# A change to a kernel

A Trainium2 kernel in raw Bass. Each change is traced through the code before it is run; then its result is given, and at the end why.

## The inputs

From the reference program:

~~~python
D_MODEL = 1024
BATCH = 1
SEQ = 512
DEPTH = 1
CHUNK = 64
HEAD_DIM = 64
N_HEADS_FOX = 8
N_HEADS_CHUNK = 8
WIDTH_FOX = N_HEADS_FOX * HEAD_DIM
WIDTH_CHUNK = N_HEADS_CHUNK * HEAD_DIM
LEFT_CHUNKS = 8
BAND_CHUNKS = LEFT_CHUNKS + 1
REL_CLIP = 128
Q_BLOCK = 128
D_FF = 2816
CONV_WIDTH = 3
LN_EPS = 1e-5
N_MOD = 6
PROJ_SIZES = (WIDTH_FOX, WIDTH_FOX, WIDTH_FOX, N_HEADS_FOX,
              WIDTH_CHUNK, WIDTH_CHUNK, WIDTH_CHUNK, D_MODEL, D_MODEL)
PROJ_COLS = sum(PROJ_SIZES)
DEPTH_2 = 2
N_MIXERS = 2
N_META = 16
N_HEADS = 16
QK_NOPE_DIM = 64
QK_ROPE_DIM = 32
QK_HEAD_DIM = QK_NOPE_DIM + QK_ROPE_DIM
V_HEAD_DIM = 64
Q_LORA_RANK = 384
KV_LORA_RANK = 256
ROPE_THETA = 10000.0
POOL_WINDOWS = (2, 4, 8, 16)
N_POOL_GROUPS = len(POOL_WINDOWS)
POOL_GROUP_DIM = D_MODEL // N_POOL_GROUPS
NORM_EPS = 1e-6
N_MLA_LAYERS = len(range(0, DEPTH_2, N_MIXERS))
N_POOL_LAYERS = DEPTH_2 - N_MLA_LAYERS
_drawn_inputs = setup_inputs
def setup_inputs(seed=0):
    out = dict(first_inputs(seed))
    for name, value in second_inputs(seed + 1).items():
        if name != "x":
            out[name + "_2"] = value
    return out
def setup_inputs(seed=0):
    import zlib
    import numpy as np
    out = dict(_drawn_inputs(seed))
    spreads = {}
    factors = {'rel_bias': 2.98, 'conv_b': 5.038, 'b_ada': 2.886, 'ffn_conv_b_2': 5.217}
    for name, (base, spread) in spreads.items():
        noise = np.random.default_rng([zlib.crc32(name.encode()), seed]).standard_normal(out[name].shape)
        drawn = base * np.exp(spread * noise) if base else spread * noise
        out[name] = __import__('jax').numpy.asarray(drawn.astype(out[name].dtype))
    for name, factor in factors.items():
        out[name] = (out[name] * factor).astype(out[name].dtype)
    return out
~~~

## The kernel

This version passes the check below. Parts that the changes do not touch are left out, as marked.

~~~python
from contextlib import ExitStack
import concourse.bass as bass
from concourse import mybir
P = 128
D = 1024
KD = D // P
S1 = 512
META = 16
S2 = S1 + META
H1 = 8
H2 = 16
FF = 2816
KF = FF // P
QB = 128
RQ, RKV = 384, 256
NOPE, ROPE = 64, 32
# ... lines 17 to 19 left out
BLK = 1024
C_PAD = P - META
SHIFT = 16
RING = 4
# ... lines 24 to 37 left out
BLK0, _n = {}, 0
for _name, _b, _t in STAGES:
    BLK0[_name] = _n
# ... lines 41 to 43 left out
BATCH = {
# ... lines 45 to 52 left out
NB = {name: b for name, b, _ in STAGES}
FULL0, FREE0, _f, _u = {}, {}, 0, [0, 0, 0, 0]
TAILS = {"wo": (1, 4), "down_b": (1, 4), "pool": (0, 8), "down_c": (1, 4)}
# ... lines 56 to 59 left out
TAIL_N = {name: j for j, name in enumerate(TAILS)}
TAIL0 = {name: sum(n for _, n in list(TAILS.values())[:j]) for name, j in TAIL_N.items()}
def tiles_in(name, k, before=None):
    return sum(1 for n, _, p in BATCH[name][:before] for j in range(n) if (p + j) % 4 == k)
# ... lines 64 to 76 left out
ATT = {"mla": (TILES2, KEYS2, S2, H2 // 2, 256)}
# ... lines 78 to 84 left out
COL2 = 512 - HALF2
HALVES = ((0, HALF2), (HALF2, S2))
FIRST = {"up_c": META - 2, "down_c": META}
POOL_TILES = (((0, META), (META, P), (META + P, P)), ((HALF2, P), (HALF2 + P, P)))
BAND = P + 16
# ... lines 90 to 102 left out
def program(nc, xT, meta, stream, ada, vecs, consts, rel, rope, yT):
    with ExitStack() as ctx:
        def sb(name, cols, dt=F32):
            return ctx.enter_context(nc.sbuf_tensor(name, [P, cols], dt))
        def region(*tensors):
            with ExitStack() as over:
                return [over.enter_context(nc.sbuf_tensor(n, [P, c], dt)) for n, c, dt in tensors]
        def sem(name):
            return ctx.enter_context(nc.semaphore(name))
        X = sb("X", KD * S2)
        (PT_hi, PT_lo) = region(("PT_hi", 2 * 4 * 256, F32R), ("PT_lo", 2 * 4 * 256, F32R))
        w_raw = sb("w_raw", RING * BLK)
        w_hi = sb("w_hi", RING * BLK, F32R)
        w_lo = sb("w_lo", RING * BLK, F32R)
        (work_r,) = region(("work_r", 4 * S2, F32R))
        work = sb("work", 4 * S2)
# ... lines 119 to 123 left out
        ones = sb("ones", P)
# ... lines 125 to 130 left out
        (lnw_r,) = region(("lnw_r", 2 * 8 * KD + WIDE1, F32R))
        lnw = sb("lnw", 2 * 8 * KD + WIDE1)
        lnc = sb("lnc", 2 * 8 + 2 + 2 * KD)
        st = sb("st", 2 * 32)
        (m_out,) = region(("m_out", KD * S2, F32))
        v_raw2, kr, v2_hi, v2_lo = region(("v_raw2", 5 * D, F32), ("kr", S2, F32), ("v2_hi", 2 * 5 * P, F32R),
                                          ("v2_lo", 2 * 5 * P, F32R))
        (_, sqx) = region(("over_H_hi", KD * S2, F32), ("sqx", KD * S2, F32))
        H_hi = sb("H_hi", KD * S2, F32R)
        H_lo = sb("H_lo", KD * S2, F32R)
        (_, QK, XC, ada_w, ada_acc) = region(
            ("shift", SHIFT, F32), ("QK", 16 * S1, F32), ("XC", KD * S2, F32), ("ada_w", KD * D, F32),
            ("ada_acc", D, F32))
        (_, _, V_hi, V_lo, rel_raw, rel_hi, rel_lo, q_hi, q_lo, k_hi, k_lo, sel_bf, F_bf, F_tmp) = region(
            ("shift_", SHIFT, F32), ("over_QK", 16 * S1, F32), ("V_hi", 4 * D, F32R), ("V_lo", 4 * D, F32R),
            ("rel_raw", 2 * 256, F32), ("rel_hi", 2 * 2 * 256, F32R), ("rel_lo", 2 * 2 * 256, F32R),
            ("q_hi", S1, F32R), ("q_lo", S1, F32R), ("k_hi", 2 * S1, F32R), ("k_lo", 2 * S1, F32R),
            ("sel_bf", 8 * P, BF16), ("F_bf", S1, BF16), ("F_tmp", S1, BF16))
# ... lines 149 to 151 left out
        mid_hi, mid_lo = region(("mid_hi", KF * S2, F32R), ("mid_lo", KF * S2, F32R))
        (Q2, K2, c_hi, c_lo, cos_t, sin_t) = region(
            ("Q2", H2 * S2, F32), ("K2", KD * S2, F32), ("c_hi", 5 * S2 + C_PAD, F32R),
            ("c_lo", 5 * S2 + C_PAD, F32R), ("cos_t", S2, F32), ("sin_t", S2, F32))
        (_, _, PT2_hi, PT2_lo, _, q2_hi, q2_lo, k2_hi, k2_lo) = region(
            ("over_Q2", H2 * S2, F32), ("over_K2", KD * S2, F32), ("PT2_hi", 4 * S2, F32R), ("PT2_lo", 4 * S2, F32R),
# ... lines 158 to 165 stand in the diff
        w_used = sem("w_used")
        full = sem("full")
        free = [sem(f"free{i}") for i in range(4)]
# ... lines 169 to 202 left out
        tail_ok, sqm_ok, sum_ok = halves("tail_ok"), halves("sqm_ok"), halves("sum_ok")
        mo_a = sem("mo_a")
        ln2_ok, r02_ok, rs2_ok = halves("ln2_ok"), halves("r02_ok"), halves("rs2_ok")
        wm_ok, xh_ok, sqx_ok = halves("wm_ok"), halves("xh_ok"), halves("sqx_ok")
        th_ok, hi_ok, hh_ok = halves("th_ok"), halves("hi_ok"), halves("hh_ok")
        band_ok, zt_ok, zh_ok, zl_ok = (sem(x) for x in ("band_ok", "zt_ok", "zh_ok", "zl_ok"))
# ... lines 209 to 219 left out
        def hf(t, k, s, name=None):
            a, b = half(s, name)
            return t[:, k * S2 + a:k * S2 + b]
        def psum_half(k, s, name=None):
            a, b = half(s, name)
            return PS[:, k, COL2 + a:COL2 + b]
# ... lines 226 to 261 left out
        def wait_tail1(eng, name, s, m):
            l = NORMS1[name]
            if s == 0 or m < 3:
                eng.wait_ge(tl1_ok, 7 * l + 4 * s + m + 1)
            else:
                eng.wait_ge(w_used, BLK0[name] + 2 * NB[name] + RING)
        def wait_y1(eng, name, s, k):
            if k < 4:
                wait_out(eng, name, 0, k, 0)
            elif s == 0:
                eng.wait_ge(y1_a, 4 * NORMS1[name] + k - 3)
# ... lines 273 to 286 stand in the diff
        def zcol(s, j):
            return st[:, 32 * s + 4 * j:32 * s + 4 * j + len(POOL_TILES[s])]
        def zroot(i):
            s, j = (0, i) if i < 3 else (1, i - 3)
            return zcol(s, 4)[:, j:j + 1]
        def v1(name, i):
            c = VEC[name]
            if isinstance(i, int):
                return vec[:, c + i:c + i + 1]
            return vec[:, ds(i + c, 1)]
        def wtile(t, slot, kk, m, cols=4):
# ... lines 298 to 305 left out
        def wait_tile(eng, name, bi, i, g=0):
            n, end, _ = BATCH[name][bi]
            if i == n - 1:
                eng.wait_ge(w_used, g * NB[name] + (BLK0[name] + end + 1 + RING))
# ... lines 310 to 313 left out
        def wait_out(eng, name, bi, i, g=0):
            eng.wait_ge(free[(BATCH[name][bi][2] + i) % 4], free_before(name, bi, i, g) + 2)
        def wait_half(eng, name, s, i):
            j, m = TAIL0[name], i % 4
            if s == 0:
                eng.wait_ge(tail_ok[0], j + i + 1)
            elif name == "pool":
                eng.wait_ge(tail_ok[1], 6 + i + 1)
            elif m < 3:
                eng.wait_ge(tail_ok[1], {"wo": 0, "down_b": 3, "down_c": 14}[name] + m + 1)
            else:
                eng.wait_ge(w_used, BLK0[name] + 2 * NB[name] + RING)
        def wait_half_out(eng, name, s, i):
            if s == 0:
                eng.wait_ge(mo_a, TAIL0[name] + i + 1)
            else:
                bi, g = (i // 4, 0) if name == "pool" else (0, 1)
                wait_out(eng, name, bi, i % 4, g)
# ... lines 332 to 336 left out
            def done(self, ins):
                ins.then_inc(self.s, 1)
                self.k += 1
            def wait(self, back=0):
                n = self.base + self.k - back
                self.eng.wait_ge(self.s, n if self.g is None else self.g * self.per + n)
# ... lines 343 to 347 left out
        def over_pairs(eng, pairs, U, step, chain=None, per=0):
# ... lines 349 to 473 left out
        def _(pe):
# ... lines 475 to 487 left out
            def begin(name, batch, i, g):
                pe.wait_ge(free[(BATCH[name][batch][2] + i) % 4], free_before(name, batch, i, g) + 1)
# ... lines 490 to 752 left out
            def w_ready(n):
                pe.wait_ge(w_lo_ok, n + 1 + RING)
# ... lines 755 to 852 left out
            def head1(name, before, x, cuts=None):
# ... lines 854 to 859 left out
                for s in range(2):
# ... lines 861 to 866 left out
                    for b in range(4):
                        last = half_block(name, b, s, 2, 2 * b, x, b == 0, b == 3,
                                          begin_tile=begin_tile if b == 0 else None, told=3 * (s == 1 and b == 3),
                                          teller=full, h_wait=h_wait, cuts=None if cuts is None else [cuts[s]],
                                          aside=None if s else (lambda m: beside(b, m)))
# ... lines 872 to 876 left out
            def bank_free(name, slot, s):
                wait_half_out(pe, name, s, TAILS[name][1] - 4 + slot)
            def sum_squares(name, s):
                j, n = TAIL_N[name], TAILS[name][1]
                bank_free(name, 0, s)
                if n == 4:
                    pe.wait_ge(sum4_ok, (1, 2, None, 3)[j])
                    pe.matmul(psum_half(0, s, name), ones[:, :], hf(RS, 0, s, name), start=True, stop=False)
                for m in range(n):
                    pe.wait_ge(sqm_ok[s], TAIL0[name] + m + 1)
                    last = pe.matmul(psum_half(0, s, name), ones[:, :], hf(work if n == 4 else sqx, m, s, name),
                                     start=n == 8 and m == 0, stop=m == n - 1)
                last.then_inc(sum_ok[s], 1)
            def sum_x_squares(name, s):
                bank_free(name, 1, s)
                for k in range(KD):
                    pe.wait_ge(sqx_ok[s], TAIL_N[name] * KD + k + 1)
                    last = pe.matmul(psum_half(1, s), ones[:, :], hf(sqx, k, s), start=k == 0, stop=k == KD - 1)
                last.then_inc(sum_ok[s], 1)
            def tail(name, x, rows):
                nb = NB[name]
                n0 = BLK0[name] + nb
                r0 = sum(rows[:nb - 4])
                if nb > 4:
                    done = 0
                    for b in range(nb - 4):
                        slot = (n0 + b) % RING
                        w_ready(n0 + b)
                        for m in range(4):
                            if b == 0:
                                begin(name, 0, m, 1)
                            for k in range(rows[b]):
                                xh, xl = x(done + k)
                                last = mm3(PS[:, m, :], wtile(w_hi, slot, k, m), wtile(w_lo, slot, k, m), xh, xl,
                                           spans(S2, name), b == 0 and k == 0, False)
                        last.then_inc(w_used, 1)
                        done += rows[b]
                for s in range(2):
                    done = r0
                    for b in range(nb - 4, nb):
# ... lines 917 to 928 stand in the diff
                        if s == 0:
                            bank_free(before, m, 0)
                        else:
                            begin(name, 0, m, 0)
                    def h_wait(k):
                        pe.wait_ge(hh_ok[s], h_base + k + 1)
                    last = half_block(name, b, s, 2, 2 * b, hx(S2), b == 0, b == 3,
                                      begin_tile=begin_tile if b == 0 else None, told=3 * (s == 1 and b == 3),
                                      teller=full, h_wait=h_wait)
                    if s == 0 and b == 2:
# ... lines 939 to 1013 stand in the diff
                pe.wait_ge(midl_ok, 1 + k + 1)
            def hx1(k):
                return H_hi[:, k * S2 + META:(k + 1) * S2], H_lo[:, k * S2 + META:(k + 1) * S2]
# ... lines 1017 to 1032 left out
            for g in range(2):
                for b in range(4):
# ... lines 1035 to 1038 left out
                    pe.wait_ge(w_lo_ok, g * 4 + (BLK0["uq"] + b + 1 + RING))
# ... lines 1040 to 1063 left out
            for b in range(2):
                slot = (BLK0["uv"] + b) % RING
                pe.wait_ge(w_lo_ok, BLK0["uv"] + b + 1 + RING)
                for t in range(5):
                    begin("uv", b, t, 0)
                    t0 = KEYS2[t][0]
# ... lines 1070 to 1077 left out
                last.then_inc(w_used, 1)
            for k in range(4):
                pe.wait_ge(free[k], FREE0["wo"][k] + 1)
# ... lines 1081 to 1090 left out
            tail("wo", ox2, (2,) * 4)
            sum_x_squares("wo", 0)
            sum_squares("wo", 1)
            head("up_b", "wo", 0, 0)
# ... lines 1095 to 1110 stand in the diff
        def _(gp):
            gp.sem_inc(w_lo_ok, RING)
            def lower(n, slot):
                gp.wait_ge(w_hi_ok, n + 1)
                o = slice(slot * BLK, (slot + 1) * BLK)
                gp.tensor_tensor(w_lo[:, o], w_raw[:, o], w_hi[:, o].bitcast(F32), ALU.subtract)\
                  .then_inc(w_lo_ok, 1)
            def lower_pieces(name):
                for n in range(BLK0[name], BLK0[name] + RING):
                    gp.wait_ge(w_hi_ok, n + 1)
                    for j in range(4):
                        o = slice(n % RING * BLK + j * 256, n % RING * BLK + (j + 1) * 256)
                        ins = gp.tensor_tensor(w_lo[:, o], w_raw[:, o], w_hi[:, o].bitcast(F32), ALU.subtract)
                    ins.then_inc(w_lo_ok, 1)
# ... lines 1125 to 1161 left out
            def lower_doubled(n):
# ... lines 1163 to 1165 left out
                for i, ((lo, _), (_, raw), (hi, _)) in enumerate(parts):
                    ins = gp.tensor_tensor(lo, raw, hi.bitcast(F32), ALU.subtract)
# ... lines 1168 to 1190 left out
            for par, rows in enumerate(TURNED):
# ... lines 1192 to 1195 left out
                gp.wait_ge(rope_lo, par + 1)
            lower_blocks(BLK0["wo"], BLK0["wo"] + 2)
            gp.wait_ge(w_lo_ok, BLK0["wo"] + 2 + RING)
            split_head2(0, 0, 0, 2)
            gp.wait_ge(stg_lo, 2)
# ... lines 1201 to 1207 left out
            def lower_one(name, b):
                lower(BLK0[name] + b, (BLK0[name] + b) % RING)
            def add_x(name, s):
                j = TAIL_N[name]
                for k in range(KD):
                    gp.wait_ge(wm_ok[s], j * KD + k + 1)
                    x = hf(X, k, s, name)
                    gp.tensor_tensor(x, x, hf(work, k % 2, s, name), ALU.add).then_inc(xh_ok[s], 1)
            lower_blocks(BLK0["wo"] + RING, BLK0["up_b"])
            add_x("wo", 0)
            for b in range(3):
# ... lines 1219 to 1232 stand in the diff
            add_x("down_c", 1)
        @block.scalar
        def _(act_):
            cnt_ = {"sq": 0, "xc": 0, "ln": 0, "t": 0, "four": 0}
            chain = Chain(act_, act)
            act_.sem_inc(p_ok, 2)
            def log_and_exp():
                act_.preload_act_table_set("natural_log_exp_and_others")
            def copy(out, in_, scale=1.0):
                return act_.activation(out, in_, ACT.Copy, scale=scale)
            def upper(name, b, g=0):
                n = BLK0[name] + b
                slot = n % RING
                per = NB[name]
                act_.wait_ge(w_in[slot], g * (16 * per // RING) + 16 * (n // RING + 1))
                act_.wait_ge(w_used, g * per + (n + 1))
                if isinstance(g, int) and BLK0["uq"] <= n + g * per < BLK0["uk"]:
                    for i, ((out, _), (_, raw)) in enumerate(zip(doubled(w_hi, n, slot), doubled(w_raw, n, slot))):
                        ins = copy(out, raw)
                        if i == 3:
                            ins.then_inc(w_hi_ok, 1)
                else:
                    o = slice(slot * BLK, (slot + 1) * BLK)
                    copy(w_hi[:, o], w_raw[:, o]).then_inc(w_hi_ok, 1)
# ... lines 1257 to 1272 left out
            def norm(n, T, eps, src, ready, mean=False):
# ... lines 1274 to 1276 left out
                for k in range(n):
# ... lines 1278 to 1284 left out
                    act_.activation(ht(work, k % bufs, T), src(k), ACT.Square).then_inc(n_sq, 1)
                    cnt_["sq"] += 1
                deviation(n, T, eps)
            def deviation(n, T, eps, bank=0, t=None):
# ... lines 1289 to 1291 left out
                act_.activation(ln, psumT(bank, T), ACT.Ln, bias=v1("eps", eps), scale=1.0 / (n * P)).then_inc(n_ln, 1)
                act_.wait_ge(n_ln, cnt_["ln"])
                act_.activation(r0, ln, ACT.Exp, scale=-0.5).then_inc(n_r0, 1)
            def take_first(name):
                if name == "down_b":
                    act_.wait_ge(band_ok, 1)
                cnt_["four"] += 1
                def take(_):
                    for m in range(4):
                        wait_tile(act_, name, 0, m)
                        tile = full_row(m_out, m, name)
                        copy(tile, PS[:, m, COL2 + FIRST.get(name, 0):COL2 + S2]).then_inc(out_sem(name, 0, m), 1)
# ... lines 1304 to 1306 left out
                        act_.activation(full_row(work, m, name), tile, ACT.Square).then_inc(sq4_ok, 1)
                stage(name, 0, take)
            def last_uppers(name):
                for b in range(RING, NB[name]):
# ... lines 1311 to 1330 stand in the diff
                                scale=1.0 / D).then_inc(ln2_ok[s], 1)
                act_.wait_ge(ln2_ok[s], c)
                act_.activation(hf(work, 3, s, name), hf(work, 2, s, name), ACT.Exp, scale=-0.5)\
                    .then_inc(r02_ok[s], 1)
            def square_x(name, s, tiles=range(KD)):
                for k in tiles:
                    act_.wait_ge(xh_ok[s], TAIL_N[name] * KD + k + 1)
                    act_.activation(hf(sqx, k, s), hf(X, k, s), ACT.Square).then_inc(sqx_ok[s], 1)
# ... lines 1339 to 1376 stand in the diff
                    act_.wait_ge(t_ok, cnt_["t"])
                    if scale is not None:
                        w = ht(work, k % 2, T)
                        chain.done(act_.activation(w, w, ACT.Identity, bias=mod[:, shift * 8 + k:shift * 8 + k + 1],
                                                   scale=modp[:, scale * 8 + k:scale * 8 + k + 1]))
                        chain.wait()
                    copy(hi(k), ht(work, k % 2, T)).then_inc(t_hi, 1)
            def round_q1(p, i):
                if p:
                    act_.wait_ge(s1_full, NQ1 * (p - 1) + i + 1)
                copy(q_hi[:, i * QB:(i + 1) * QB], q_raw1(p, i)).then_inc(qh_ok, 1)
            def round_k1(p):
                if p >= 2:
                    act_.wait_ge(s1_full, NQ1 * (p - 1))
                copy(k_part1(k_hi, p), k_raw1(p)).then_inc(kh_ok, 1)
# ... lines 1392 to 1402 left out
            def attention1():
# ... lines 1404 to 1418 left out
                def take_out(p):
                    for par in range(2):
                        act_.wait_ge(pv1_done, 4 * p + 2 + par + 1)
                        copy(o_part1(p, par, 0), o_psum1(par)).then_inc(o1_hi, 1)
# ... lines 1423 to 1476 left out
                def take_out(p):
                    act_.wait_ge(pv_done, p * 4 + 6)
                    copy(OK_hi[:, ds(p * S2 + SHIFT, S2)], PS[:, 3, 256:256 + S2]).then_inc(o_hi, 1)
# ... lines 1480 to 1680 left out
            def take_uq(g, bi, j):
# ... lines 1682 to 1684 left out
                act_.activation(Q2[PLAIN[j], o:o + S2], PS[PLAIN[j], m, COL2:COL2 + S2], ACT.Copy,
                                scale=(NOPE + ROPE) ** -0.5).then_inc(q_ok, 1)
# ... lines 1687 to 1718 left out
            def before_up(name, s0):
                c = 2 * TAIL_N[name]
                root(0, c + 2)
                root(1, c + 1)
                for k in range(KD):
                    round_h(0, s0, k)
                    if k >= 3:
                        square_x(name, 1, (k - 3,))
                square_x(name, 1, range(KD - 3, KD))
                root(1, c + 2)
                for k in range(KD):
                    round_h(1, s0, k)
# ... lines 1731 to 1734 left out
            next_upper("wo", 0)
            square_x("wo", 0, range(0, 4))
            next_upper("wo", 1)
            square_x("wo", 0, range(4, 8))
            next_upper("wo", 2)
            take_half("wo", 1)
# ... lines 1741 to 1775 stand in the diff
            take_half("down_c", 0)
            root(0, 7, "down_c")
            take_half("down_c", 1)
            for i in range(RING):
                next_upper("down_c", i)
            root(1, 7, "down_c")
        @block.vector
        def _(v):
            cnt_ = {"r0": 0, "mean": 0, "hi": 0}
            chain = Chain(v, dve)
            for k in range(4):
                v.sem_inc(free[k], 1)
            v.sem_inc(pt_lo, 2)
            v.sem_inc(o_lo, 1)
            v.sem_inc(midl_ok, 1)
            v.sem_inc(a_ok, 4)
            v.sem_inc(ml_ok, 4)
# ... lines 1793 to 1993 left out
                def take_out(p):
                    for par in range(2):
                        v.wait_ge(o1_hi, 2 * p + par + 1)
                        v.tensor_tensor(o_part1(p, par, 1), o_psum1(par), o_part1(p, par, 0).bitcast(F32),
                                        ALU.subtract).then_inc(o1_lo, 1)
# ... lines 1999 to 2045 left out
                def take_out(p):
                    v.wait_ge(o_hi, p + 1)
                    v.tensor_tensor(OQ_lo[:, ds(p * (2 * S2), S2)], PS[:, 3, 256:256 + S2],
                                    OK_hi[:, ds(p * S2 + SHIFT, S2)].bitcast(F32), ALU.subtract)\
                        .then_inc(o_lo, 1)
# ... lines 2051 to 2188 left out
                    ins = v.scalar_tensor_tensor(w, x, v1("mix_pre", k), r, ALU.mult, ALU.mult)
# ... lines 2190 to 2308 left out
            def weigh(name, s, gain, i0, k):
                j = TAIL_N[name]
                if TAILS[name][1] == 8 or k >= 4:
                    wait_half_out(v, name, s, k if TAILS[name][1] == 8 else k - 4)
                if k >= 2:
                    v.wait_ge(xh_ok[s], j * KD + k - 1)
                v.scalar_tensor_tensor(hf(work, k % 2, s, name), hf(m_out, k, s, name), v1(gain, i0 + k),
                                       hf(RS, 0, s, name), ALU.mult, ALU.mult).then_inc(wm_ok[s], 1)
# ... lines 2317 to 2325 left out
            def before_up(name, gain, i0, base, h0, p0):
                c = 2 * TAIL_N[name]
                root(0, c + 2)
                for k in range(KD + 1):
                    if k < KD:
                        make_h(0, base, p0, k)
                    if k == 2:
                        root(1, c + 1)
                    if k:
                        lower_h(0, base, h0, k - 1)
                    if k >= 3:
                        weigh(name, 1, gain, i0, k - 3)
                for k in range(KD - 2, KD):
                    weigh(name, 1, gain, i0, k)
                root(1, c + 2)
                for k in range(KD + 1):
                    if k < KD:
                        make_h(1, base, p0, k)
                    if k:
                        lower_h(1, base, h0, k - 1)
            def make_bands():
                wide = BAND + 16
                def ones_of(i):
                    return ht(work, i // 3)[:, i % 3 * wide:(i % 3 + 1) * wide]
                def cut_of(g):
                    o = 2 * wide + 16 * g
                    return ht(work, 1)[:, o:o + 16]
                v.wait_ge(midl_ok, 2 * KF + 1)
# ... lines 2354 to 2357 left out
                for g in range(4):
                    w = POOLS[g]
                    chain.wait()
                    chain.done(v.tensor_tensor(ones_of(g + 1)[:, 16:], ones_of(g)[:, 16:],
                                               ones_of(g)[:, 16 - w // 2:wide - w // 2], ALU.add))
                    chain.wait()
                    chain.done(v.scalar_tensor_tensor(band(g), ones_of(g + 1)[:, 16:], 1.0 / w, ones_of(0)[:, 16:],
                                                      ALU.mult, ALU.subtract))
# ... lines 2366 to 2385 stand in the diff
                v.wait_ge(r02_ok[s], 4)
                a, r0 = zcol(s, 3), zcol(s, 2)
                chain.done(v.scalar_tensor_tensor(a, r0, -0.5, r0, ALU.mult, ALU.mult))
                chain.wait()
                chain.done(v.tensor_tensor(a, a, zcol(s, 0), ALU.mult))
# ... lines 2391 to 2402 stand in the diff
            for t in (c_hi, c_lo):
                chain.done(v.memset(t[:, 5 * S2:].bitcast(F32), 0.0))
            for i in range(4):
# ... lines 2406 to 2418 left out
            def lower_kv(k):
                cnt_["hi"] += 1
                v.wait_ge(t_hi, cnt_["hi"])
                v.tensor_tensor(ht(c_lo, 3 + k, S2), ht(K2, 2 + k, S2), ht(c_hi, 3 + k, S2).bitcast(F32),
                                ALU.subtract).then_inc(h_ok, 1)
# ... lines 2424 to 2465 left out
            for k in range(KD):
                weigh("wo", 0, "mix_post", 0, k)
            before_up("wo", "mix_post", 0, 0, 0, 0)
            ffn("up_b", S2, 1, 44, KF)
# ... lines 2470 to 2495 stand in the diff
                root(s, 7, "down_c")
                for k in range(KD):
                    weigh("down_c", s, "ffn_post", KD, k)
# ... lines 2499 to 2509 left out
    def cut(m, c0, width, kk=2):
# ... lines 2511 to 2616 left out
~~~

## The check

Each version is built for the chip and then run in the instruction-level simulator with its race detector on. The run must end, and the outputs must be finite and agree with the reference within bounds. A version can fail by a data race, a semaphore race, a deadlock, NaN or inf, wrong values, a read of memory that it has not written, or a refusal by the build. The simulator fills memory that was never written with NaN and refuses most reads of bytes that still belong to an earlier tile.

## Change 1, to the kernel above

~~~diff
--- before.py
+++ after.py
@@ -158,8 +158,8 @@
             ("over_c", 2560, F32), ("q2_hi", 2 * S2, F32R), ("q2_lo", 2 * S2, F32R),
             ("k2_hi", 2 * S2, F32R), ("k2_lo", 2 * S2, F32R))
         (OQ_lo, OK_hi) = region(("OQ_lo", H2 * S2 - SHIFT, F32R), ("OK_hi", SHIFT + KD * S2, F32R))
-        z_hi, z_lo, sqp = region(("z_hi", 5 * D, F32R), ("z_lo", 5 * D, F32R), ("sqp", KD * S2, F32))
-        (_, bands) = region(("over_mid", 2 * KF * S2, F32), ("bands", 3 * BAND, F32R))
+        (z_all,) = region(("z_all", 5 * D, F32))
+        (_, bands) = region(("over_mid", 2 * KF * S2, F32), ("bands", 3 * BAND, F32))
         PS = ctx.enter_context(nc.psum_tensor("PS", [P, 4, 2 * 512], F32))
         w_in = [sem(f"w_in{i}") for i in range(RING)]
         w_hi_ok, w_lo_ok = sem("w_hi_ok"), sem("w_lo_ok")
@@ -273,14 +273,23 @@
             else:
                 wait_out(eng, name, 0, k - 4, 1)
         def band(g):
-            return bands[:, g * BAND:(g + 1) * BAND] if g < 3 else lnw_r[:, 0:BAND]
-        def band0(g, lo=0):
-            o = BAND + 16 * (4 * lo + g - lo)
-            return lnw_r[:, o:o + 16]
-        def z_tile(t, i, m=None):
-            return t[:, i * D:(i + 1) * D] if m is None else t[:, i * D + m * P:i * D + (m + 1) * P]
+            return bands[:, g * BAND:(g + 1) * BAND] if g < 3 else lnw[:, 0:BAND]
+        def band0(g):
+            return lnw[:, BAND + 16 * g:BAND + 16 * g + 16]
+        def z_tile(i, m=None):
+            return z_all[:, i * D:(i + 1) * D] if m is None else z_all[:, i * D + m * P:i * D + (m + 1) * P]
         def z_psum(i):
-            return (1, 2, 3, 2, 3)[i]
+            return (3, 1, 2, 1, 2)[i]
+        def z_out(eng, i):
+            eng.wait_ge(*((zh_ok, 2), (zh_ok, 1), (zl_ok, 1), (zh_ok, 3), (zl_ok, 2))[i])
+        def z_done(eng, i):
+            if i == 4:
+                eng.wait_ge(w_used, BLK0["pool"] + 2 + RING)
+            else:
+                eng.wait_ge(zt_ok, (3, 1, 2, 4)[i])
+        def pool_ps(m, s):
+            a, b = HALVES[s]
+            return PS[:, 3, 512 * (m % 2) + a:512 * (m % 2) + b] if s == 0 else PS[:, 1 + m % 3, COL2 + a:COL2 + b]
         def zstat(s):
             n = len(POOL_TILES[s])
             return PS[:, 0, 512 * s:512 * s + n * P].rearrange("p (t c) -> p t c", c=P)[:, :, 0]
@@ -917,12 +926,12 @@
                         first, final = b == 0, b == nb - 1
                         last = half_block(name, nb + b, s, rows[b], done, x, first, final,
                                           begin_tile=(lambda m: begin(name, 0, m, 1)) if first else None,
-                                          told=(4 - s) * final, teller=tail_ok[s])
+                                          told=(4 - s) * final, teller=tail_ok[s],
+                                          aside=(lambda m: sum_squares(name, 0) if m == 2 else None)
+                                          if s and first else None)
                         if s:
                             last.then_inc(w_used, 1)
                         done += rows[b]
-                        if s == 1 and b == nb - 4:
-                            sum_squares(name, 0)
             def head(name, before, s, h_base):
                 for b in range(4):
                     def begin_tile(m):
@@ -939,75 +948,81 @@
                         sum_x_squares(before, 1)
                     if s:
                         last.then_inc(w_used, 1)
+            def pool_rows(i, k):
+                slot, z = (BLK0["pool"] + k // 4) % RING, z_psum(i)
+                t0, tn = (POOL_TILES[0] + POOL_TILES[1])[i]
+                o, w = k // 2 * 256, slot * BLK + k % 4 * 256
+                last = pe.matmul(PS[0:tn, z, o:o + 256], X[:, k * S2 + t0:k * S2 + t0 + tn], w_raw[:, w:w + 256],
+                                 start=k % 2 == 0, stop=k % 2 == 1)
+                if i == 4 and k % 4 == 3:
+                    last.then_inc(w_used, 1)
+                elif i < 4 and k == KD - 1:
+                    last.then_inc(zt_ok, 1)
+            def pool_norm(s, k):
+                pe.wait_ge(sqx_ok[s], TAIL_N["down_b"] * KD + k + 1)
+                for i, (t0, _) in enumerate(POOL_TILES[s]):
+                    o = 512 * s + i * P
+                    last = pe.matmul(PS[:, 0, o:o + P], sqx[:, k * S2 + t0:k * S2 + t0 + P], ones[:, :],
+                                     start=k == 0 and i == 0, stop=k == KD - 1, skip_group_check=True)
+                if k == KD - 1:
+                    last.then_inc(sum_ok[s], 1)
             def pool_tiles(s):
-                first = 3 * s
-                for b in range(2):
-                    n = BLK0["pool"] + b
-                    slot = n % RING
-                    w_ready(n)
-                    for i, (t0, tn) in enumerate(POOL_TILES[s], first):
-                        z = z_psum(i)
-                        if s:
-                            pe.wait_ge(mo_a, TAIL0["pool"] + 8)
-                        elif b == 0:
-                            bank_free("down_b", z, 0)
-                        else:
-                            begin("pool", 0, z, 0)
-                        for kk in range(4):
-                            kt = 4 * b + kk
-                            if i == first:
-                                pe.wait_ge(hh_ok[s], KD + kt + 1)
-                            xs = slice(kt * S2 + t0, kt * S2 + t0 + tn)
-                            ws = slice(slot * BLK + kk * 256, slot * BLK + (kk + 1) * 256)
-                            o = b * 512 + kk // 2 * 256
-                            for j, (l, r) in enumerate(((H_lo, w_hi), (H_hi, w_lo), (H_hi, w_hi))):
-                                last = pe.matmul(PS[0:tn, z, o:o + 256], l[:, xs], r[:, ws],
-                                                 start=kk % 2 == 0 and j == 0, stop=kk % 2 == 1 and j == 2)
-                        if b == 1 and i < 4:
-                            last.then_inc(zt_ok, 1)
-                    if s:
-                        last.then_inc(w_used, 1)
-                    elif b == 0:
+                for k in range(KD):
+                    if s == 0 and k % 4 == 0:
+                        pe.wait_ge(w_hi_ok, BLK0["pool"] + k // 4 + 1)
+                    pe.wait_ge(xh_ok[s], TAIL_N["down_b"] * KD + k + 1)
+                    for i in ((3, 4) if s else (1, 2)):
+                        if s and k == 0:
+                            z_out(pe, i - 2)
+                        elif s == 0 and k == 0:
+                            bank_free("down_b", z_psum(i), 0)
+                        elif s == 0 and k == 4:
+                            begin("pool", 0, z_psum(i), 0)
+                        pool_rows(i, k)
+                    if s == 0 and k == 1:
                         sum_squares("down_b", 1)
-            def pool_norms(s):
-                for k in range(KD):
-                    pe.wait_ge(sqx_ok[s], TAIL_N["down_b"] * KD + k + 1)
-                    for i, (t0, _) in enumerate(POOL_TILES[s]):
-                        o = 512 * s + i * P
-                        last = pe.matmul(PS[:, 0, o:o + P], sqp[:, k * S2 + t0:k * S2 + t0 + P], ones[:, :],
-                                         start=k == 0 and i == 0, stop=k == KD - 1, skip_group_check=True)
-                last.then_inc(sum_ok[s], 1)
+                    if k >= 2:
+                        pool_norm(s, k - 2)
+                for k in (KD - 2, KD - 1):
+                    pool_norm(s, k)
+                if s == 0:
+                    bank_free("down_b", z_psum(0), 0)
+                    begin("pool", 0, z_psum(0), 0)
+                    for k in range(KD):
+                        pool_rows(0, k)
+            def pool_square(s, m):
+                pe.wait_ge(sqm_ok[s], TAIL0["pool"] + m + 1)
+                last = pe.matmul(psum_half(0, s), ones[:, :], hf(sqx, m, s), start=m == 0, stop=m == 7)
+                if m == 7:
+                    last.then_inc(sum_ok[s], 1)
             def pool_half(s):
                 pe.wait_ge(band_ok, 1)
-                pe.wait_ge(zl_ok, 5 if s else 3)
+                for i in ((2, 3, 4) if s else (1, 2, 0)):
+                    z_out(pe, i)
                 for m in range(8):
-                    if m < 4:
-                        if s == 0:
-                            bank_free("down_b", m, 0)
-                        else:
-                            begin("pool", 0, m, 0)
-                    elif s == 0:
-                        pe.wait_ge(mo_a, TAIL0["pool"] + m - 3)
-                    else:
-                        begin("pool", 1, m - 4, 0)
-                    g = m // 2
-                    out = PS[:, m % 4, COL2:]
+                    if s == 0 and m >= 2:
+                        pe.wait_ge(mo_a, TAIL0["pool"] + m - 2 + 1)
+                    elif s and m == 2:
+                        pe.wait_ge(mo_a, TAIL0["pool"] + 8)
+                    elif s and m >= 3:
+                        wait_half_out(pe, "pool", 1, m - 3)
+                    g, (a0, _) = m // 2, HALVES[s]
+                    out = pool_ps(m, s)
                     if s == 0:
                         parts = ((1, META, P, 0, BAND), (2, META + P, P, 0, P), (0, 16, META, 16, 32))
                     else:
                         parts = ((2, HALF2, P, P, BAND), (3, HALF2, P, 0, BAND), (4, HALF2 + P, P, 0, P))
                     for i, (tile, t0, rows_, a, b) in enumerate(parts):
-                        for t in (z_lo, z_hi):
-                            last = pe.matmul(out[:, t0:t0 + b - a], z_tile(t, tile, m)[0:rows_], band(g)[0:rows_, a:b],
-                                             start=i == 0 and t is z_lo, stop=s == 1 and i == 2 and t is z_hi,
-                                             skip_group_check=True)
+                        last = pe.matmul(out[:, t0 - a0:t0 - a0 + b - a], z_tile(tile, m)[0:rows_], band(g)[0:rows_, a:b],
+                                         start=i == 0, stop=s == 1 and i == 2, skip_group_check=True)
                     if s == 0:
-                        for t, lo in ((z_lo, 0), (z_hi, 1), (z_hi, 0)):
-                            if lo and g == 0:
-                                continue
-                            last = pe.matmul(out[:, 0:META], z_tile(t, 0, m)[0:META], band0(g, lo)[0:META],
-                                             start=False, stop=t is z_hi and not lo, skip_group_check=True)
+                        last = pe.matmul(out[:, 0:META], z_tile(0, m)[0:META], band0(g)[0:META], start=False, stop=True,
+                                         skip_group_check=True)
                     last.then_inc(tail_ok[s], 1)
+                    if m >= 2:
+                        pool_square(s, m - 2)
+                for m in (6, 7):
+                    pool_square(s, m)
             def ready_mg(k):
                 pe.wait_ge(ml_ok, 4 + k + 1)
             def ready_mid(k):
@@ -1095,16 +1110,12 @@
             head("up_b", "wo", 1, 0)
             ffn2("up_b", "down_b", KF)
             pool_tiles(0)
-            pool_norms(0)
+            pool_tiles(1)
             pool_half(0)
-            sum_squares("pool", 0)
-            pool_tiles(1)
-            pool_norms(1)
+            pool_half(1)
             sum_x_squares("pool", 0)
-            pool_half(1)
-            sum_squares("pool", 1)
-            head("up_c", "pool", 0, 2 * KD)
-            head("up_c", "pool", 1, 2 * KD)
+            head("up_c", "pool", 0, KD)
+            head("up_c", "pool", 1, KD)
             ffn2("up_c", "down_c", 2 * KF)
             sum_squares("down_c", 1)
         @block.gpsimd
@@ -1219,14 +1230,14 @@
                 lower_one("up_b", b)
             add_x("wo", 1)
             lower_blocks(BLK0["up_b"] + 3, BLK0["pool"])
-            lower_one("pool", 0)
             add_x("down_b", 0)
-            lower_one("pool", 1)
             add_x("down_b", 1)
+            gp.wait_ge(w_used, BLK0["pool"] + 2 + RING)
+            gp.sem_inc(w_lo_ok, 2)
             lower_one("up_c", 0)
             lower_one("up_c", 1)
+            lower_one("up_c", 2)
             add_x("pool", 0)
-            lower_one("up_c", 2)
             add_x("pool", 1)
             lower_blocks(BLK0["up_c"] + 3, NBLK)
             add_x("down_c", 0)
@@ -1311,20 +1322,18 @@
                     upper(name, b, 1)
             def next_upper(name, i):
                 upper(name, NB[name] + i, 1)
-            def take_half(name, s, tiles=range(4), scale=None):
-                four = TAILS[name][1] == 4
-                if four and s == 0:
+            def square_half(name, s):
+                if s == 0:
                     act_.wait_ge(sum4_ok, cnt_["four"])
-                def scale_of(i):
-                    return 1.0 if scale is None else v1(scale, i)
-                for i in tiles:
-                    wait_half(act_, name, s, i if four else i | 1)
-                    act_.activation(hf(work if four else sqx, i, s, name), psum_half(i % 4, s, name), ACT.Square,
-                                    scale=scale_of(i))\
-                        .then_inc(sqm_ok[s], 1)
-                for i in tiles:
-                    copy(hf(m_out, i + 4 * four, s, name), psum_half(i % 4, s, name), scale_of(i))\
-                        .then_inc(free[i % 4] if s else mo_a, 1)
+                for i in range(4):
+                    wait_half(act_, name, s, i)
+                    act_.activation(hf(work, i, s, name), psum_half(i, s, name), ACT.Square).then_inc(sqm_ok[s], 1)
+            def copy_half(name, s):
+                for i in range(4):
+                    copy(hf(m_out, i + 4, s, name), psum_half(i, s, name)).then_inc(free[i] if s else mo_a, 1)
+            def take_half(name, s):
+                square_half(name, s)
+                copy_half(name, s)
             def root(s, c, name=None):
                 act_.wait_ge(sum_ok[s], c)
                 act_.activation(hf(work, 2, s, name), psum_half((c + 1) % 2, s, name), ACT.Ln, bias=v1("eps", 1),
@@ -1339,38 +1348,30 @@
             def round_h(s, base, k):
                 act_.wait_ge(th_ok[s], base + k + 1)
                 copy(hf(H_hi, k, s), hf(work, k % 2, s)).then_inc(hi_ok[s], 1)
-            def upper_pool(b):
+            def grow_pool(b):
                 n = BLK0["pool"] + b
                 slot = n % RING
                 act_.wait_ge(w_in[slot], 16 * (n // RING + 1))
-                act_.wait_ge(w_used, n + 1)
                 for kk in range(4):
                     w = w_raw[:, slot * BLK + kk * 256:slot * BLK + (kk + 1) * 256]
-                    chain.done(copy(w, w, v1("mix_pre", KD + 4 * b + kk)))
-                chain.wait()
-                o = slice(slot * BLK, (slot + 1) * BLK)
-                copy(w_hi[:, o], w_raw[:, o]).then_inc(w_hi_ok, 1)
-            def round_x(s, k):
-                act_.wait_ge(xh_ok[s], TAIL_N["down_b"] * KD + k + 1)
-                copy(hf(H_hi, k, s), hf(X, k, s)).then_inc(hi_ok[s], 1)
-            def square_pool(s, k):
-                act_.wait_ge(xh_ok[s], TAIL_N["down_b"] * KD + k + 1)
-                if s == 0 and k == 0:
-                    act_.wait_ge(w_used, BLK0["pool"] + RING)
-                act_.activation(hf(sqp, k, s), hf(X, k, s), ACT.Square).then_inc(sqx_ok[s], 1)
+                    ins = copy(w, w, v1("mix_pre", KD + 4 * b + kk))
+                ins.then_inc(w_hi_ok, 1)
             def root_pool(s):
                 act_.wait_ge(sum_ok[s], 4)
                 act_.activation(zcol(s, 1), zstat(s), ACT.Ln, bias=v1("eps", 1), scale=1.0 / D).then_inc(ln2_ok[s], 1)
                 act_.wait_ge(ln2_ok[s], 4)
                 act_.activation(zcol(s, 2), zcol(s, 1), ACT.Exp, scale=-0.5).then_inc(r02_ok[s], 1)
-            def take_z(s):
+            def take_z(i):
+                s, tn = (0, POOL_TILES[0][i][1]) if i < 3 else (1, POOL_TILES[1][i - 3][1])
                 act_.wait_ge(rs2_ok[s], 4)
-                for i, (_, tn) in enumerate(POOL_TILES[s], 3 * s):
-                    if i < 4:
-                        act_.wait_ge(zt_ok, i + 1)
-                    else:
-                        act_.wait_ge(w_used, BLK0["pool"] + 2 + RING)
-                    copy(z_tile(z_hi, i)[0:tn], PS[0:tn, z_psum(i), :], zroot(i)[0:tn]).then_inc(zh_ok, 1)
+                z_done(act_, i)
+                copy(z_tile(i)[0:tn], PS[0:tn, z_psum(i), :], zroot(i)[0:tn]).then_inc(zh_ok, 1)
+            def square_out(s, m):
+                wait_half(act_, "pool", s, m)
+                act_.activation(hf(sqx, m, s), pool_ps(m, s), ACT.Square, scale=v1("pool_scale", m))\
+                    .then_inc(sqm_ok[s], 1)
+            def take_out(m):
+                copy(hf(m_out, m, 1), pool_ps(m, 1), v1("pool_scale", m)).then_inc(free[m % 4], 1)
             def split(n, T, hi, scale=None, shift=None):
                 for k in range(n):
                     cnt_["t"] += 1
@@ -1741,35 +1742,35 @@
             next_upper("wo", 3)
             before_up("wo", 0)
             ffn("up_b", "down_b", S2, 1, KF)
+            grow_pool(0)
+            grow_pool(1)
             take_half("down_b", 0)
             root(0, 3)
-            upper_pool(0)
-            upper_pool(1)
-            for k in range(KD):
-                round_x(0, k)
-                if k >= 2:
-                    square_pool(0, k - 2)
-            square_pool(0, 6)
-            square_pool(0, 7)
-            take_half("down_b", 1)
+            square_x("down_b", 0, range(0, 5))
+            square_half("down_b", 1)
+            square_x("down_b", 0, range(5, KD))
+            copy_half("down_b", 1)
             root(1, 3)
             next_upper("down_b", 2)
+            next_upper("down_b", 3)
+            square_x("down_b", 1)
             root_pool(0)
+            take_z(1)
             take_z(0)
-            next_upper("down_b", 3)
-            for k in range(KD):
-                round_x(1, k)
-            take_half("pool", 0, range(0, 4), "pool_scale")
-            take_half("pool", 0, range(4, 8), "pool_scale")
+            root_pool(1)
+            square_out(0, 0)
+            square_out(0, 1)
+            take_z(3)
+            for m in range(2, 8):
+                square_out(0, m)
+            upper("pool", RING)
             root(0, 5)
-            for k in range(KD):
-                square_pool(1, k)
-            root_pool(1)
-            square_x("pool", 0)
-            take_z(1)
-            take_half("pool", 1, range(0, 4), "pool_scale")
-            upper("pool", RING)
-            take_half("pool", 1, range(4, 8), "pool_scale")
+            for m in range(8):
+                square_out(1, m)
+                take_out(m)
+                if m >= 4:
+                    square_x("pool", 0, (m - 4,))
+            square_x("pool", 0, range(4, KD))
             upper("pool", RING + 1)
             before_up("pool", KD)
             ffn("up_c", "down_c", S2, 2, 2 * KF)
@@ -2366,20 +2367,11 @@
                     c = VEC["cnt"] + 16 * g
                     chain.done(v.tensor_tensor(cut_of(g), ones_of(g + 1)[:, 16:32], vec[:, c:c + 16], ALU.mult))
                     chain.wait()
-                    chain.done(v.tensor_tensor(cut_of(g), cut_of(g), ones_of(0)[:, 16:32], ALU.subtract))
-                    chain.wait()
-                    chain.done(v.tensor_copy(band0(g), cut_of(g)))
-                    if g:
-                        chain.wait()
-                        ins = v.tensor_tensor(band0(g, 1), cut_of(g), band0(g).bitcast(F32), ALU.subtract)
-                        if g < 3:
-                            chain.done(ins)
-                        else:
-                            ins.then_inc(band_ok, 1)
-            def lower_x(s, k):
-                v.wait_ge(hi_ok[s], KD + k + 1)
-                v.tensor_tensor(hf(H_lo, k, s), hf(X, k, s), hf(H_hi, k, s).bitcast(F32), ALU.subtract)\
-                    .then_inc(hh_ok[s], 1)
+                    ins = v.tensor_tensor(band0(g), cut_of(g), ones_of(0)[:, 16:32], ALU.subtract)
+                    if g < 3:
+                        chain.done(ins)
+                    else:
+                        ins.then_inc(band_ok, 1)
             def root_pool(s):
                 v.wait_ge(ln2_ok[s], 4)
                 chain.done(v.tensor_scalar(zcol(s, 0), zstat(s), 1.0 / D, RMS_EPS, ALU.mult, ALU.add))
@@ -2391,12 +2383,12 @@
                 chain.wait()
                 v.scalar_tensor_tensor(zcol(s, 4), a, 1.5, r0, ALU.add, ALU.mult).then_inc(rs2_ok[s], 1)
                 v.wait_ge(rs2_ok[s], 4)
-            def lower_z(s):
-                for i, (_, tn) in enumerate(POOL_TILES[s], 3 * s):
-                    v.wait_ge(zh_ok, i + 1)
-                    v.scalar_tensor_tensor(z_tile(z_lo, i)[0:tn], PS[0:tn, z_psum(i), :], zroot(i)[0:tn],
-                                           z_tile(z_hi, i)[0:tn].bitcast(F32), ALU.mult, ALU.subtract)\
-                        .then_inc(zl_ok, 1)
+            def take_z(i):
+                z_done(v, i)
+                v.tensor_scalar(z_tile(i), PS[:, z_psum(i), :], zroot(i), None, ALU.mult).then_inc(zl_ok, 1)
+            def take_out(m):
+                v.wait_ge(sqm_ok[0], TAIL0["pool"] + m + 1)
+                v.tensor_scalar(hf(m_out, m, 0), pool_ps(m, 0), v1("pool_scale", m), None, ALU.mult).then_inc(mo_a, 1)
             def take_dqkv(bi, m, dst):
                 wait_tile(v, "dqkv", bi, m)
                 v.tensor_copy(dst, psum2(m)).then_inc(out_sem("dqkv", bi, m), 1)
@@ -2470,26 +2462,23 @@
             make_bands()
             add_four(2)
             root(0, 3)
-            for k in range(KD + 2):
-                if k < KD:
-                    weigh("down_b", 0, "ffn_post", 0, k)
-                if k >= 2:
-                    lower_x(0, k - 2)
+            for k in range(KD):
+                weigh("down_b", 0, "ffn_post", 0, k)
             root(1, 3)
-            for k in range(4):
+            for k in range(KD):
                 weigh("down_b", 1, "ffn_post", 0, k)
             root_pool(0)
-            lower_z(0)
-            for k in range(4, KD):
-                weigh("down_b", 1, "ffn_post", 0, k)
-            for k in range(KD):
-                lower_x(1, k)
+            take_z(2)
+            root_pool(1)
+            take_out(0)
+            take_out(1)
+            take_z(4)
+            for m in range(2, 8):
+                take_out(m)
             root(0, 5)
             for k in range(KD):
                 weigh("pool", 0, "mix_post", KD, k)
-            root_pool(1)
-            lower_z(1)
-            before_up("pool", "mix_post", KD, 2 * KD, 2 * KD, KD)
+            before_up("pool", "mix_post", KD, KD, KD, KD)
             ffn("up_c", S2, 2, 88, 2 * KF, FIRST["down_c"])
             add_four(3, "down_c")
             for s in range(2):
~~~

### Trace

1. The diff, hunk by hunk.
 - Regions: `z_hi`, `z_lo`, `sqp` become one F32 `z_all`; `bands` becomes F32.
 - Helpers: `band`/`band0` use `lnw`; `z_psum` is now `(3,1,2,1,2)`; `z_out`, `z_done` and `pool_ps` are new.
 - `tail`: the call `sum_squares(name, 0)` after block `nb - 4` goes, replaced by an `aside` on `half_block`, given `if s and first`.
 - PE pool: fp32 matmuls of `X` with `w_raw`, norms and squares interleaved; banks of slots 0 to 3; `zt_ok`, `w_used`, `sum_ok`, `tail_ok`.
 - PE main order: both `pool_tiles`, then both `pool_half`; head bases 2*KD become KD.
 - Pool engine: pool lowering is replaced by a wait on `w_used` and `sem_inc(w_lo_ok, 2)`.
 - Scalar: `take_half` is split; `grow_pool`, `take_z(i)`, `square_out`, `take_out` and a new order.
 - Vector: shorter `make_bands`, `take_z`, `take_out`, new order; `lower_x` and `lower_z` go.

2. Regions. `z_all` is 5*1024*4 = 20480 bytes, less than the three tensors it replaces, at the same base. `lnw_r` was placed by `region` just before `lnw` with the same width, so `lnw` names the same bytes. `band(3)` uses columns 0..143 and `band0` 144..207, inside 128+WIDE1 as far as the old wider use (to 272) fitted. No growth.

3. `make_bands`. The last write is `ins = v.tensor_tensor(band0(g), ...)`. For g = 0..2 it goes to `chain.done`, and the next trip opens with `chain.wait()`. For g = 3 it carries `band_ok`. PE waits `band_ok, 1` before the first band read. Closed.

4. PSUM of the pool. POOL_TILES give HALF2 = 16+128+128 = 272, COL2 = 240. `pool_ps(m, 0)` is slot 3, bank m%2, columns 0..271. `pool_ps(m, 1)` is the second bank of slot 1+m%3.
 - Tile 3 takes slot 1 after `z_out(pe, 1)`, which is zh_ok >= 1; scalar takes tiles 1, 0, 3 in that order, giving zh_ok 1, 2, 3. Vector takes 2, 4, giving zl_ok 1, 2. All five entries of `z_out` agree.
 - `zt_ok` is counted by PE in the order i = 1, 2, 0, 3, so `(3, 1, 2, 4)[i]` agrees.
 - Half 1, m = 2 lands in slot 3 bank 1, where half 0, m = 7 stood; PE waits `mo_a` >= 8+8, vector's last `take_out`. Closed.

5. Are the statistics overwritten before they are read? `pool_square(0, 0)` writes slot 0, columns 240..511, over `zstat(0)`. It waits for `sqm_ok[0]` >= 9, given by `square_out(0, 0)`, which scalar issues after `take_z(0)` and hence after `rs2_ok[0]` >= 4, which follows vector's reads of `zstat(0)`. Closed.

6. `grow_pool`: four in-place copies, only the last with `w_hi_ok`. The Trainium skill's PSUM page calls the ScalarE queue strict FIFO; the next reader, PE, waits `w_hi_ok` >= BLK0["pool"]+b+1. The raw slot must outlive PE: the Pool engine holds `w_lo_ok` back until `w_used` reaches BLK0["pool"]+2+RING, and `pool_rows(4, 3)` and `(4, 7)` supply those two, with i = 4 the last tile. The DMA's own wait is in lines left out.

7. The `tail` hunk. Old: `if s == 1 and b == nb - 4: sum_squares(name, 0)`, once for every name. New: the lambda exists only under `if s and first`, and `first, final = b == 0, b == nb - 1`. The loop is `for b in range(nb - 4, nb)`. Is b = 0 ever reached for each name?
 - "wo": `tail("wo", ox2, (2,) * 4)`, so nb = 4 and b runs 0..3. At s = 1, b = 0 the aside runs at m = 2. The call survives.
 - "down_b": KF = 2816/128 = 22 row tiles. `wtile(t, slot, kk, m, cols=4)` cuts a block of BLK = 1024 columns into row tiles of four 128-column output tiles, 512 columns, so a block holds at most 2 row tiles and a pass of four outputs takes at least 22/2 = 11 blocks. The `if nb > 4` branch with `for b in range(nb - 4)` exists for this case, and it does the starting at `b == 0 and k == 0`. The second loop then starts at b = nb - 4, which is at least 7. `first` is False on all of them.
 - "down_c" has the same 22 row tiles: b is again at least 7, `first` False.
 Could NB be 4 there? Four blocks would hold 8 row tiles, not 22. So no.

8. Does anything else issue `sum_squares("down_b", 0)`? The printed PE code has `sum_squares("wo", 1)`, `sum_squares("down_b", 1)` inside `pool_tiles(0)`, `sum_squares("down_c", 1)`, and the old pool calls, now replaced by `pool_square`. Half 0 of "down_b" had only the call in `tail`. The left-out body of `ffn2` is unchanged, and the old code counted exactly one there: `sum_ok[0]` is 1 and 2 for "wo", 3 for this call, 4 for the pool norms (`root_pool` waits for 4), 5 and 6 for "pool", 7 for "down_c". A second call in unchanged code would have broken those constants.

9. What then waits? After "wo", `sum_ok[0]` is 2. Scalar issues `grow_pool(0)`, `grow_pool(1)`, `take_half("down_b", 0)`, then `root(0, 3)`, whose `act_.wait_ge(sum_ok[s], c)` needs 3.
 - The next increment of `sum_ok[0]` in PE's program is in `pool_norm(0, 7)`, behind `sqx_ok[0]` >= TAIL_N["down_b"]*KD + 1 = 9. Those squares come from `square_x("down_b", 0, ...)`, which scalar issues after `root(0, 3)`.
 - PE stops earlier still: `pool_tiles(0)` at k = 0 waits `xh_ok[0]` >= 9, from `add_x("down_b", 0)`, which waits `wm_ok[0]`, from vector's `weigh("down_b", 0, ...)`, behind vector's own `root(0, 3)`. That root depends on scalar's Ln and Exp.
 The cycle is closed: scalar waits for PE, PE for the Pool engine, that for vector, vector for scalar. No schedule escapes it.

10. Remaining places, briefly. In "wo" the aside waits for squares and copies of half 0, which scalar makes from `tail_ok[0]`; these do not need the block in hand, and bank 0 differs from half 1's bank 1. `sqx` lies on `H_lo`; `square_out(0, m)` overwrites it only after `root_pool(1)`, hence after PE's norms. Vector's `tensor_scalar` on `PS[:, 2, :]` has one PSUM tensor input and a `[P, 1]` scalar, which is legal. The head base KD matches the removal of the pool's uses of `hi_ok` and `hh_ok`.

11. Weighing. Banks, counters and operands of the new pool stage agree. The fault is the condition `if s and first` in `tail`, which drops the half-0 sum of squares for both tails of more than four blocks. "down_b" meets it first, with certainty: the forecast is that scalar's `root(0, 3)` never sees `sum_ok[0]` reach 3 and the kernel hangs after the down_b tail, before any wrong value could be written to the output.

Verdict before the run: it deadlocks (chance of passing: 4 in 100).

### Result

The version deadlocked.

~~~text
DeadlockException: Deadlock detected!
simulate(): machine quiescent with 37 timeline(s) still parked — deadlock:
  core 0 I-11924: parked on SemWait { wait: SyncWait { sync_type: semaphore, id: 207, ant_name: Some("sum_ok_a"), wait_mode: sem_ge_imm, wait_value: Some(3), wait_reg: None }, receive_overhead_ns: 8 }
  core 0 I-14776: parked on SemWait { wait: SyncWait { sync_type: semaphore, id: 210, ant_name: Some("ln2_ok_a"), wait_mode: sem_ge_imm, wait_value: Some(3), wait_reg: None }, receive_overhead_ns: 7 }
[cut]
~~~

## Trying a fix

Steps 7 to 9 found this fault. `I-11924` is parked on `sum_ok_a` for 3, the count of scalar's `root(0, 3)`; `I-14776` waits for `ln2_ok_a` to reach 3, vector's side of that root. The list of 37 is cut. Key the `aside` to `nb - 4`.

~~~diff
--- before.py
+++ after.py
@@ -929,5 +929,5 @@
                                           told=(4 - s) * final, teller=tail_ok[s],
                                           aside=(lambda m: sum_squares(name, 0) if m == 2 else None)
-                                          if s and first else None)
+                                          if s and b == nb - 4 else None)
                         if s:
                             last.then_inc(w_used, 1)
~~~

Block `nb - 4` is visited once in half 1 for every name, so `sum_ok[0]` gets its third and, later, its seventh count. The sum writes bank 0 of slot 0 while the open half 1 groups lie in bank 1, and its waits need only half 0. The risk is a second fault in the new pool stage, which the hang kept from running; its printed counters agree, so a pass is likely. Chance of passing: 83 in 100.

The patched version passed the check.

The run confirms that the kernel ends with outputs within bounds; the patched version was not run on a chip. The patch cures the fault and gives up nothing of the change; restoring the old call after the block would feed the same count (not run). "its waits need only half 0" is false: the call also waits for `sum4_ok`, which scalar's squares over full rows, both halves, of the first four outputs feed; none of them needs the block in hand. The lines that raise `sum4_ok` are left out. That vector's root waits on `ln2_ok_a` rests on left-out lines.

## Why change 1 failed

The rule comes from the code: a call that adds 1 to a counted semaphore must be reached once for each count that a wait expects from it. Before the change, `b == nb - 4` named the first block of the half loop whatever `nb` was, so each tail made its call. A chip would hang too (not run): the Trainium skill's page on hangs lists an unsatisfiable set of semaphore waits as a cause.

The trace in hindsight. Step 7 decided it, by running b from `nb - 4`, at least 7; steps 8 and 9 followed the missing increment to `root(0, 3)`. Recounted: HALF2 = 272, COL2 = 240, 20480 bytes, `xh_ok[0]` >= 9 at PE, and `sqm_ok[0]` >= 9 all hold. One figure of step 2 is false: it has the old use of `lnw_r` reach 272, but `band0(3, 1)` began at 144 + 16 * 6 = 240 and ended at 256; the new use ends at 208, so that step's conclusion stands. Step 7 inferred that nb is at least 11 from the tile counts, since `STAGES` is left out; step 8 inferred what the left-out `ffn2` does from the counts, and step 6 left the weight DMA's wait to unseen lines. The patched version keeps the new pool stage unchanged, so its banks, counters and operands raise no complaint in the simulator; that settles nothing about the chip.

To carry over. When a call moves under a new guard inside a loop shared by several names, run the loop's range for each name and check that the guard is true exactly once where the old one was, then check the semaphore count that the call feeds.
